# A change to a kernel

A Trainium2 kernel in raw Bass. Each change is traced through the code before it is run; then its result is given, and at the end why.

## The inputs

From the reference program:

~~~python
D_MODEL = 1024
BATCH = 1
SEQ = 256
DEPTH = 2
D_CONV = 256
CONV_WIDTH = 3
D_SSM = 256
SSM_GROUP = 16
N_SSM_GROUPS = D_SSM // SSM_GROUP
SSM_STATE = 64
DT_MIN = 1e-3
DT_MAX = 1e-1
N_Q_HEADS = 8
N_KV_HEADS = 2
HEAD_DIM = 64
D_ATTN = N_Q_HEADS * HEAD_DIM
D_KV = N_KV_HEADS * HEAD_DIM
WINDOW = 128
BLOCK = 128
N_BRANCH = 3
D_FF = 2816
ALPHA = (2 * DEPTH) ** 0.25
BETA = (8 * DEPTH) ** -0.25
LN_EPS = 1e-5
D_IN = 3 * D_CONV + D_SSM + D_ATTN + 2 * D_KV + N_BRANCH * D_MODEL
kernel_name = 'hybrid_gated_conv_s5_swa_macaron_deepnorm'
~~~

The reference program's inputs, by name, type and shape:

~~~text
x: float32 [1, 256, 1024]
ffn1_w_gate: float32 [2, 1024, 2816]
ffn1_w_up: float32 [2, 1024, 2816]
ffn1_w_down: float32 [2, 2816, 1024]
ln1_g: float32 [2, 1024]
ln1_b: float32 [2, 1024]
w_in: float32 [2, 1024, 4864]
conv_w: float32 [2, 3, 256]
conv_b: float32 [2, 256]
ssm_a_re: float32 [2, 16, 64]
ssm_a_im: float32 [2, 16, 64]
ssm_log_dt: float32 [2, 16]
ssm_b_re: float32 [2, 16, 64, 16]
ssm_b_im: float32 [2, 16, 64, 16]
ssm_c_re: float32 [2, 16, 16, 64]
ssm_c_im: float32 [2, 16, 16, 64]
ssm_d: float32 [2, 256]
ssm_w_glu: float32 [2, 256, 256]
attn_sinks: float32 [2, 8]
w_br_conv: float32 [2, 256, 1024]
w_br_ssm: float32 [2, 256, 1024]
w_br_attn: float32 [2, 512, 1024]
w_out: float32 [2, 1024, 1024]
ln2_g: float32 [2, 1024]
ln2_b: float32 [2, 1024]
ffn2_w_gate: float32 [2, 1024, 2816]
ffn2_w_up: float32 [2, 1024, 2816]
ffn2_w_down: float32 [2, 2816, 1024]
ln3_g: float32 [2, 1024]
ln3_b: float32 [2, 1024]
~~~

## The kernel

This version passes the check below. Parts that the changes do not touch are left out, as marked.

~~~python
import math
from contextlib import ExitStack
import concourse.bass as bass
from concourse import mybir
F32 = mybir.dt.float32
F32R = mybir.dt.float32r
BF16 = mybir.dt.bfloat16
ALU = mybir.AluOpType
ACT = mybir.ActivationFunctionType
AX = mybir.AxisListType
P = 128
DEPTH, D, SEQ, DFF = 2, 1024, 256, 2816
KC = D // P
NT = SEQ // P
# ... lines 15 to 17 left out
PAIRS = ((4, 5), (6, 7), (0, 1), (2, 3))
SLOTS = 3
CHUNK = 2048
# ... lines 21 to 24 left out
LAYER_CHUNKS = 2 * FFN_CHUNKS + MIX_CHUNKS
# ... lines 26 to 32 left out
OFF_B, OFF_C, OFF_H, OFF_U, OFF_Q, OFF_K, OFF_G = 0, 256, 512, 768, 1024, 1536, 1792
HD, HEADS = 64, 8
# ... lines 35 to 41 left out
DMAS = [1] * LAYER_CHUNKS
# ... lines 43 to 49 left out
LANDED = [16 * sum(DMAS[_j] for _j in range(_k % SLOTS, _k + 1, SLOTS)) for _k in range(LAYER_CHUNKS)]
LANDED_LAYER = [16 * sum(DMAS[_s::SLOTS]) for _s in range(SLOTS)]
N_LN = 96
ROW_ARE, ROW_AIM, ROW_DT, ROW_CW, ROW_CB, ROW_D, N_SMALL = 0, 16, 32, 48, 60, 64, 68
class Events:
    def __init__(self, sem, layer, before=0, unit=1):
        self.sem, self.layer, self.before, self.unit = sem, layer, before, unit
    def at(self, l, n):
        return l * (self.layer * self.unit) + (n + self.before) * self.unit
# ... lines 59 to 64 left out
def trunk(nc, x, ffn1_w_gate, ffn1_w_up, ffn1_w_down, ln1_g, ln1_b, w_in, conv_w, conv_b,
# ... lines 66 to 69 left out
    with ctx:
# ... lines 71 to 79 left out
        raw = [sb(f"raw{s}", [P, CHUNK]) for s in range(SLOTS)]
        w_hi = [sb(f"w_hi{s}", [P, CHUNK], F32R) for s in range(SLOTS)]
        w_lo = [sb(f"w_lo{s}", [P, CHUNK], F32R) for s in range(SLOTS)]
        xT = sb("xT", [P, KC, 2, SEQ], F32R)
        xtok = sb("xtok", [P, NT, D])
# ... lines 85 to 112 left out
        rot_c, rot_s, first_w_hi, first_w_lo = overlay(
# ... lines 114 to 120 left out
        zero_b, uT = overlay([("zero_b", [P, 512], BF16)], [("uT", [P, 2, SEQ], F32)])
# ... lines 122 to 125 left out
        small_rows = tp[:, 1].rearrange("p a t -> p (a t)")[0:N_SMALL, 0:P]
        dt_rows = tp[:, 1].rearrange("p a t -> p (a t)")[ROW_DT:ROW_DT + 16, P:P + 2]
        lnT = sb("lnT", [P, 6, DEPTH, KC])
        smallT = sb("smallT", [P, N_SMALL])
        sc, bnst, mv, veps, rstd = overlay(
            [("sc", [P, 7, STATE_TILES], F32)],
            [("bnst", [P, NT, 2, 6], F32), ("mv", [P, NT, 2], F32), ("veps", [P, NT], F32), ("rstd", [P, NT], F32)])
# ... lines 133 to 136 left out
        cb_cur = sb("cb_cur", [P, 2])
        d_cur = sb("d_cur", [P, 2])
        ident = sb("ident", [P, P])
        mhalf = sb("mhalf", [P, 1])
        warm = sb("warm", [P, 1])
        ps = ctx.enter_context(nc.psum_tensor("ps", [P, 8, 512], F32))
        hid_dram = nc.dram_tensor("hid_dram", (4, 32, 4, P), F32, kind="Internal").ap()
# ... lines 144 to 151 stand in the diff
        layer_landed = Events(sem("layer_landed"), 7, unit=16)
        glu_landed = Events(sem("glu_landed"), 1, unit=16)
        zeros_made = Events(sem("zeros_made"), 1)
        gb_landed = Events(sem("gb_landed"), 6, unit=16)
        consts_made = sem("consts_made")
        zero_made, ident_made = sem("zero_made"), sem("ident_made")
        rows_made, pro_tp, pro_small = (
            sem("rows_made"), sem("pro_tp"), sem("pro_small"))
        hi_made = Events(sem("hi_made"), LAYER_CHUNKS)
        lo_made = Events(sem("lo_made"), LAYER_CHUNKS, before=SLOTS)
        used = Events(sem("used"), LAYER_CHUNKS, before=SLOTS)
# ... lines 163 to 171 left out
        res_made = Events(sem("res_made"), 3 * NT)
        var_made = Events(sem("var_made"), 3 * NT)
        rstd_made = Events(sem("rstd_made"), 3 * NT)
        xn_made = Events(sem("xn_made"), 3 * 4)
        tp_made = Events(sem("tp_made"), 3 * NT, before=NT)
        tp_upper = Events(sem("tp_upper"), 3 * NT, before=NT)
        xTf_dve = Events(sem("xTf_dve"), 3 * 2)
        xTf_act = Events(sem("xTf_act"), 3 * 6)
        x_hi = Events(sem("x_hi"), 3 * 8, before=8)
        x_lo = Events(sem("x_lo"), 3 * 8, before=8)
# ... lines 182 to 184 left out
        second_hi, second_lo = Events(sem("second_hi"), 3, before=1), Events(sem("second_lo"), 3, before=1)
# ... lines 186 to 233 left out
        def cols(slot):
            return slot[:, :].rearrange("p (c n) -> p c n", c=KC)
        def wide(slot):
            return slot[:, :].rearrange("p (c n) -> p c n", c=2)
        def paired(slot):
            return slot[:, :].rearrange("p (c n) -> p c n", c=4)
        block = ctx.enter_context(nc.Block())
# ... lines 241 to 251 stand in the diff
                slot = k % SLOTS if slot is None else slot
                sp.wait_ge(lo_made.sem, lo_made.at(l, k - SLOTS + 1))
                sp.sem_inc(carried, 1)
                for dst, src in parts(raw[slot]):
                    sp.dma_start(dst, src).then_inc(landed[slot], 16)
            def at_layer(w, l):
                return w[bass.ds(l, 1)].rearrange("a r n -> (a r) n")
            def columns(w, l, c0):
                return lambda r: [(cols(r), at_layer(w, l).rearrange("(c p) n -> p c n", p=P)[:, :, bass.ds(c0, 256)])]
            def gate_up(w_gate, w_up, l, upper, c0):
                def parts(r):
                    for n, w in enumerate((w_gate, w_up)):
                        src = at_layer(w, l).rearrange("(c p) n -> p c n", p=P)
                        yield paired(r)[:, :, n * 256:n * 256 + 256], src[:, 4 * upper:4 * upper + 4, bass.ds(c0, 256)]
                return parts
            def rows(w, l, r0):
                return lambda r: [(wide(r), at_layer(w, l)[bass.ds(r0, 256)].rearrange("(c p) n -> p c n", p=P))]
            def load_norm(l, g, b):
                for n, v in enumerate((g, b)):
                    sp.dma_start(gb[:, n, :], v[bass.ds(l, 1)].to_broadcast([P, D])).then_inc(gb_landed.sem, 16)
            def turn_hidden(l, n):
                sp.wait_ge(blocks_made.sem, blocks_made.at(l, n))
                for a in range(4):
                    sp.dma_start(hid_dram.rearrange("g i a r -> a i g r")[a],
                                 hid_blocks[32 * a:32 * a + 32, :].rearrange("i (g r) -> i g r", g=4)
                                 ).then_inc(blocks_out.sem, 16)
                sp.wait_ge(blocks_out.sem, blocks_out.at(l, n))
                sp.dma_start(hid_turned, hid_dram.rearrange("g i a r -> (g i) (a r)")).then_inc(h_turned.sem, 16)
# ... lines 280 to 294 stand in the diff
                    load(l, k0 + i * 3 - 1, gate_up(w_gate, w_up, l, 1, i * 256), 2)
                    turn_hidden(l, f * (STEPS - 1) + i - 1)
                    load(l, k0 + i * 3, gate_up(w_gate, w_up, l, 0, i * 256), 0)
                    load(l, k0 + i * 3 + 1, rows(w_down, l, i * 256 - 256), 1)
                before_last()
                load(l, k0 + FFN_CHUNKS - 1, rows(w_down, l, DFF - 256))
                turn_hidden(l, (f + 1) * (STEPS - 1))
            def q_columns(l, a):
                def parts(r):
                    src = at_layer(w_in, l).rearrange("(c p) n -> p c n", p=P)
                    for m in range(2):
                        for hf in range(2):
                            c0, to = OFF_Q + (4 * hf + 2 * a + m) * HD, (2 * m + hf) * HD
# ... lines 308 to 318 left out
            def attn_columns(l, half):
                def parts(r):
                    n = slice(512 * half, 512 * half + 512)
                    for hf in range(2):
                        src = at_layer(w_br_attn, l)[hf * 256:hf * 256 + 256]
# ... lines 324 to 331 left out
            for l in range(DEPTH):
                def params():
                    if l:
                        sp.wait_ge(xn_made.sem, xn_made.at(l, 0))
# ... lines 336 to 343 left out
                    sp.dma_start(sinks[:, :], attn_sinks[bass.ds(l, 1)].to_broadcast([P, HEADS])).then_inc(small, 16)
                def norm1():
                    sp.wait_ge(x_made.sem, x_made.at(l, 1))
# ... lines 347 to 349 left out
                def vectors():
                    dma = sp.dma_start
                    dma(dt_rows[:, :], ssm_log_dt.rearrange("l (t g) -> (l t) g", g=2)).then_inc(small_landed, 16)
                    for row, v in ((ROW_ARE, ssm_a_re), (ROW_AIM, ssm_a_im)):
                        dma(small_rows[row:row + 16, :],
                            v.rearrange("l (t g) s -> (l t) (g s)", g=2)).then_inc(small_landed, 16)
                    dma(small_rows[ROW_CW:ROW_CW + 12, :],
                        conv_w.rearrange("l w (c p) -> (l w c) p", p=P)).then_inc(small_landed, 16)
                    for row, v in ((ROW_CB, conv_b), (ROW_D, ssm_d)):
                        dma(small_rows[row:row + 4, :], v.rearrange("l (c p) -> (l c) p", p=P)).then_inc(small_landed, 16)
                    for n, v in enumerate((ln1_g, ln1_b, ln2_g, ln2_b, ln3_g, ln3_b)):
                        dma(ln_rows[16 * n:16 * n + 16, :],
                            v.rearrange("l (c p) -> (l c) p", p=P)).then_inc(small_landed, 16)
# ... lines 363 to 367 left out
                for p in range(GATE_PAIRS):
                    load(l, MIX0 + PAIR0 + 2 * p, gate_pair(l, p, 1))
                    load(l, MIX0 + PAIR0 + 2 * p + 1, gate_pair(l, p, 0))
                    if p == 3:
                        sp.wait_ge(yc_made.sem, yc_made.at(l, 1))
# ... lines 373 to 379 left out
                def norm2():
                    sp.wait_ge(sum_made.sem, sum_made.at(l, 2))
                    load_norm(l, ln2_g, ln2_b)
                def norm3():
                    sp.wait_ge(x_made.sem, x_made.at(l, 3))
                    load_norm(l, ln3_g, ln3_b)
                load_ffn(l, 1, ffn2_w_gate, ffn2_w_up, ffn2_w_down, norm2, nothing, norm3)
            sp.wait_ge(out_made, 1)
            sp.dma_start(out[0, 0:P, :], xtok[:, 0, :]).then_inc(out_stored, 16)
            for h in range(2):
                part = slice(h * 512, h * 512 + 512)
                sp.wait_ge(out_made, 2 + h)
                sp.dma_start(out[0, P:2 * P, part], xtok[:, 1, part]).then_inc(out_stored, 16)
            sp.wait_ge(out_stored, 16 * 3)
        @block.tensor
        def _(pe):
            mm = nc.tensor.matmul
            def take(l, k):
                pe.wait_ge(lo_made.sem, lo_made.at(l, k + 1))
            def project(slot, bank):
# ... lines 400 to 407 left out
                last.then_inc(used.sem, 1)
            def by_token(t, c, hi, lo, o):
                h, w, tok = cols(hi)[:, c, :], cols(lo)[:, c, :], slice(t * P, t * P + P)
# ... lines 411 to 413 left out
            def gate_up(hi, lo, t, c, bank):
                h, w = paired(hi)[:, c % 4, :], paired(lo)[:, c % 4, :]
                o, tok = ps[:, bank, :], slice(t * P, t * P + P)
                mm(o, xT[:, c, 0, tok], h, start=c == UPPER_FIRST[0], stop=False, skip_group_check=True)
                mm(o, xT[:, c, 0, tok], w, start=False, stop=False, skip_group_check=True)
                return mm(o, xT[:, c, 1, tok], h, start=False, stop=c == UPPER_FIRST[-1], skip_group_check=True)
            def first_gate_up(l, norm, t, p):
                pe.wait_ge(x_lo.sem, x_lo.at(l, 8 * norm + 4 * t + p + 1))
                hi, lo = (first_w_hi, first_w_lo) if p < 2 else (w_hi[0], w_lo[0])
                for c in PAIRS[p]:
                    last = gate_up(hi, lo, t, c, t)
                if t and p % 2:
                    last.then_inc(used.sem, 1)
            def accumulate(slot, buf, start=False, stop=False, tiles=range(NT), halves=((0, 1),)):
                h, w = wide(w_hi[slot]), wide(w_lo[slot])
                for t in tiles:
                    for half in halves:
                        for c in range(2):
                            tok = slice(t * P, t * P + P)
                            for left, right, first in ((rows_hi, h, True), (rows_hi, w, False), (rows_lo, h, False)):
                                for n in half:
                                    last = mm(acc[:, t, n, :], left[:, buf, c, tok], right[:, c, n * 512:n * 512 + 512],
                                              start=start and first and c == 0,
                                              stop=stop and left is rows_lo and c == 1, skip_group_check=True)
                        if half == (0,):
                            last.then_inc(acc_done.sem, 1)
                return last
# ... lines 441 to 450 stand in the diff
                    if c == KC - 1:
                        last.then_inc(tp_upper.sem, 1)
                last.then_inc(tp_made.sem, 1)
            def gate_up_by_token(l, f, norm):
                k0 = FFN0[f]
                take(l, k0)
                first_gate_up(l, norm, 0, 0)
                first_gate_up(l, norm, 0, 1)
                pe.wait_ge(second_lo.sem, second_lo.at(l, 2 * f))
                first_gate_up(l, norm, 0, 2)
                transposes(l, norm, 1)
                take(l, k0 + 1)
                first_gate_up(l, norm, 0, 3)
                for p in range(4):
                    first_gate_up(l, norm, 1, p)
            def gate_up_of_input():
# ... lines 467 to 492 stand in the diff
                    gate_up_of_input()
                else:
                    gate_up_by_token(l, f, norm)
                def half(slot, upper):
                    for t in range(NT):
                        for c in range(4 * upper, 4 * upper + 4):
                            last = gate_up(w_hi[slot], w_lo[slot], t, c, 4 + t)
                        if t == 0:
                            first_tile = last
                    last.then_inc(used.sem, 1)
                    return first_tile
                def turn_hidden(n, t, bank):
                    pe.wait_ge(h_made.sem, h_made.at(l, n))
                    for m in range(2):
                        at = m * SEQ + t * P
                        last = nc.tensor.transpose(ps[:, bank, at:at + P], hid[:, m, t * P:t * P + P], ident[:, :])
                    last.then_inc(hT_done.sem, 1)
                def step(i):
                    pe.wait_ge(h_made.sem, h_made.at(l, s0 + i))
                    take(l, k0 + i * 3 - 1)
                    half(2, 1)
                    take(l, k0 + i * 3)
                    return half(0, 0)
# ... lines 516 to 528 stand in the diff
                accumulate(1, 0, start=True).then_inc(used.sem, 1)
                with pe.Fori(2, STEPS - 1) as i:
                    step(i)
                    down(i)
                    accumulate(1, 0).then_inc(used.sem, 1)
                step(STEPS - 1).then_inc(half_used.sem, 1)
                turn_hidden(s0 + STEPS, 0, 6)
# ... lines 536 to 538 left out
                take(l, k0 + FFN_CHUNKS - 1)
                pe.wait_ge(h_lo.sem, h_lo.at(l, s0 + STEPS))
                accumulate(2, 1, stop=True, tiles=(0,), halves=((0,), (1,))).then_inc(acc_done.sem, 1)
                accumulate(1, 0, tiles=(1,)).then_inc(used.sem, 1)
# ... lines 543 to 545 left out
                accumulate(2, 1, stop=True, tiles=(1,), halves=((1,),)).then_inc(used.sem, 1)
            for l in range(DEPTH):
                ffn(l, 0, -1, lambda: transposes(l, 0, 0))
                def first_products(t, p):
                    pe.wait_ge(x_lo.sem, x_lo.at(l, 4 * t + p + 1))
# ... lines 551 to 553 left out
                    if t and p % 2:
                        last.then_inc(used.sem, 1)
# ... lines 556 to 578 left out
                def gate_by_token():
                    take(l, MIX0 + GT)
                    pe.wait_ge(proj_read.sem, proj_read.at(l, GT - 1))
                    slot = (MIX0 + GT) % SLOTS
# ... lines 583 to 585 left out
                    last.then_inc(used.sem, 1)
                def gates_upper(p):
                    take(l, MIX0 + PAIR0 + 2 * p)
                    slot = (MIX0 + PAIR0 + 2 * p) % SLOTS
# ... lines 590 to 593 left out
                    last.then_inc(used.sem, 1)
                def gates_lower(p):
                    take(l, MIX0 + PAIR0 + 2 * p + 1)
                    slot = (MIX0 + PAIR0 + 2 * p + 1) % SLOTS
                    for t in range(NT):
                        for c in range(4):
                            last = gate_up(w_hi[slot], w_lo[slot], t, c, 5 - t)
                        last.then_inc((used if t else tile_done).sem, 1)
# ... lines 602 to 621 left out
                def transpose_probs(S, parts, g0):
                    for g in range(parts):
                        b = (6, 7, 0, 1, 2, 3)[g0 + g]
                        for n in range(4):
                            i = 4 * g + n
                            src = S[:, i // 2, (i % 2) * P:(i % 2) * P + P] if parts == 4 else S[:, i, :]
# ... lines 628 to 697 left out
                def branch(half, y, kc, yc, bank, slot):
                    h, w = paired(w_hi[slot]), paired(w_lo[slot])
                    for t in range(NT):
                        o, tok = ps[:, bank + t, :], slice(t * P, t * P + P)
# ... lines 702 to 707 left out
                def attention(half):
# ... lines 709 to 714 left out
                    branch(half, y_attn, range(4), 0, 2, (MIX0 + ATTN[half]) % SLOTS).then_inc(used.sem, 1)
# ... lines 716 to 723 left out
                def states_out(half):
# ... lines 725 to 729 left out
                    branch(half, y_cs, range(2, 4), 2, 4, (MIX0 + CONV_SSM[half]) % SLOTS).then_inc(used.sem, 1)
# ... lines 731 to 753 left out
                output(0).then_inc(used.sem, 1)
                output(1, (0,))
                turn_sums(1)
                output(1, (1,)).then_inc(used.sem, 1)
                output(2, (0,))
                output(3, (0,), ((0,), (1,))).then_inc(acc_done.sem, 1)
                output(2, (1,)).then_inc(used.sem, 1)
                output(3, (1,), ((0,),))
                transposes(l, 1, 0)
                output(3, (1,), ((1,),)).then_inc(used.sem, 1)
                ffn(l, 1, 1, lambda: transposes(l, 2, 0) if l < DEPTH - 1 else None)
        @block.scalar
        def _(sc_):
            act_ = nc.scalar.activation
            def split(l, k, slot=None, land=None, after=None):
                s = k % SLOTS if slot is None else slot
                n = LANDED[k] if land is None else land
                sc_.wait_ge(landed[s], l * LANDED_LAYER[s] + n)
                sc_.wait_ge(used.sem, used.at(l, (k - SLOTS if after is None else after) + 1))
                nc.scalar.copy(w_hi[s][:, :], raw[s][:, :]).then_inc(hi_made.sem, 1)
            def split_halves(l, stage):
                k = K0[stage] + 1
                sc_.wait_ge(landed[1], l * LANDED_LAYER[1] + LANDED[k])
                sc_.wait_ge(used.sem, used.at(l, k - 1 - SLOTS + 1))
                for n, made in ((slice(0, CHUNK // 2), second_hi), (slice(CHUNK // 2, CHUNK), hi_made)):
                    nc.scalar.copy(w_hi[0][:, n], raw[1][:, n]).then_inc(made.sem, 1)
            def split_first(l, stage):
                sc_.wait_ge(landed[0], l * LANDED_LAYER[0] + LANDED[K0[stage]])
                hi = kv_w_hi if stage == 1 else first_w_hi
                nc.scalar.copy(hi[:, :], raw[0][:, :]).then_inc(hi_made.sem, 1)
# ... lines 784 to 791 left out
            def last_hidden_hi(l, n, t, bank):
                sc_.wait_ge(hT_done.sem, hT_done.at(l, n))
                tok = slice(t * P, t * P + P)
                nc.scalar.copy(rows_hi[:, 1, :, tok], ps[:, bank, :].rearrange("p (m t) -> p m t", m=2)[:, :, tok]
                               ).then_inc(h_hi.sem, 1)
            def discretise(l):
                sc_.wait_ge(in_made.sem, in_made.at(l, 1))
                act_(sc[:, 0, :], in_cur[:, 2, :], ACT.Exp).then_inc(state_act.sem, 1)
                sc_.wait_ge(state_dve.sem, state_dve.at(l, 1))
                act_(st_cur[:, 0], sc[:, 1, :], ACT.Exp).then_inc(state_act.sem, 1)
                sc_.wait_ge(state_dve.sem, state_dve.at(l, 2))
                act_(st_cur[:, 2], sc[:, 2, :], ACT.Sin).then_inc(state_act.sem, 1)
                act_(sc[:, 3, :], sc[:, 2, :], ACT.Sin, scale=0.5).then_inc(state_act.sem, 1)
            def ffn(l, f, ahead):
# ... lines 806 to 812 stand in the diff
                    split(l, k0 + i * 3 + 1, 1, LANDED[k0 + 1] + i * 16)
                    hidden_hi(l, b0 + i)
                    split(l, k0 + i * 3 + 2, 2, LANDED[k0 + 2] + i * 32)
                    silu(l, s0 + i + 1, pair(k0 + i * 3))
                    split(l, k0 + i * 3 + 3, 0, LANDED[k0] + i * 32 + 32)
                step(1)
# ... lines 819 to 822 left out
                split(l, k0 + FFN_CHUNKS - 2)
                hidden_hi(l, b0 + STEPS - 1)
                split(l, k0 + FFN_CHUNKS - 1)
# ... lines 826 to 830 left out
            def x_split(ks, t):
                tok = slice(t * P, t * P + P)
                nc.scalar.copy(xT[:, ks, 0, tok], xTf[:, ks, tok]).then_inc(x_hi.sem, 1)
            def norm(l, norm_):
# ... lines 835 to 842 left out
                sc_.wait_ge(tp_upper.sem, tp_upper.at(l, norm_ * NT + 1))
                evacuate(0, 0, 1)
                evacuate(0, 1, 2)
                sc_.wait_ge(tp_made.sem, tp_made.at(l, norm_ * NT + 1))
                evacuate(0, 2, 3)
                evacuate(0, 3, 4)
                sc_.wait_ge(tp_upper.sem, tp_upper.at(l, norm_ * NT + 2))
                evacuate(1, 0, 5)
                evacuate(1, 1, 6)
                for p in (2, 3):
                    sc_.wait_ge(xTf_dve.sem, xTf_dve.at(l, norm_ * 2 + p - 1))
                    x_split(slice(PAIRS[p][0], PAIRS[p][1] + 1), 1)
            def turn_input():
# ... lines 856 to 876 stand in the diff
                ffn(l, 0, lambda: split_first(l, 1))
                split_halves(l, 1)
                norm(l, 0)
                def bank(k):
                    return ps[:, 4 + k % 2, :]
                def read(k, dst):
                    sc_.wait_ge(used.sem, used.at(l, MIX0 + k + 1))
                    nc.scalar.copy(dst, bank(k).rearrange("p (m t) -> p m t", m=2)).then_inc(proj_read.sem, 1)
                def gate_first(k, src, dst):
                    sc_.wait_ge(used.sem, used.at(l, MIX0 + k + 1))
                    act_(dst, src, ACT.Sigmoid).then_inc(proj_read.sem, 1)
                def gate(p, t):
                    if t:
                        sc_.wait_ge(used.sem, used.at(l, MIX0 + PAIR0 + 2 * p + 2))
                    else:
                        sc_.wait_ge(tile_done.sem, tile_done.at(l, p + 1))
                    act_(gates[:, p + 1, t, :], ps[:, 5 - t, :], ACT.Sigmoid).then_inc(proj_read.sem, 1)
# ... lines 894 to 919 left out
                sc_.wait_ge(used.sem, used.at(l, MIX0 + GS + 1))
# ... lines 921 to 923 left out
                nc.scalar.copy(vz[:, :, 1, HD:P], kv[:, :, P + HD:2 * P]).then_inc(proj_read.sem, 1)
# ... lines 925 to 938 left out
                nc.scalar.copy(kz[HD:P, 1, :], ps[HD:P, 0, 0:SEQ]).then_inc(kz_made.sem, 1)
# ... lines 940 to 956 left out
                act_(esink[:, :, :], esink[:, :, :], ACT.Exp).then_inc(exp_made.sem, 1)
# ... lines 958 to 984 left out
                nc.scalar.copy(y_cs[:, 0:2, 0, :], cv_h[:, :, :]).then_inc(yc_hi.sem, 1)
# ... lines 986 to 992 left out
                act_(sw[:, 0, 0], td[:, 0], ACT.Gelu_apprx_tanh).then_inc(gelu_made.sem, 1)
# ... lines 994 to 996 left out
                act_(td[:, 0], ps[:, 0, :].rearrange("p (m t) -> p m t", m=2), ACT.Sigmoid).then_inc(glu_sig.sem, 1)
                sc_.wait_ge(ys_made.sem, ys_made.at(l, 1))
                nc.scalar.copy(y_cs[:, 2:4, 0, :], td[:, 1]).then_inc(ys_hi.sem, 1)
                split(l, MIX0 + 21)
                def sum_hi_(j):
                    sc_.wait_ge(sT_done.sem, sT_done.at(l, j + 1))
                    if j >= 2:
                        sc_.wait_ge(used.sem, used.at(l, MIX0 + OUT[j - 2] + 1))
# ... lines 1005 to 1024 left out
        def _(pool):
            links = Chain()
            tt, memset = nc.gpsimd.tensor_tensor, nc.gpsimd.memset
            memset(zero_b[:, :], 0.0).then_inc(zero_made, 1)
            memset(ident[:, :], 0.0).then_inc(pool_chain, 1)
# ... lines 1030 to 1042 left out
            def deviations(l, norm_):
                for t in range(NT):
                    pool.wait_ge(var_made.sem, var_made.at(l, norm_ * NT + t + 1))
                    tt(rstd[:, t:t + 1], veps[:, t:t + 1], mhalf[:, :], ALU.pow).then_inc(rstd_made.sem, 1)
            for l in range(DEPTH):
                pool.wait_ge(cur_made.sem, cur_made.at(l, 1))
                n = 1
                while n < SEQ:
                    k = min(STATE_TILES, 512 // n)
                    for t in range(0, STATE_TILES, k):
# ... lines 1053 to 1062 left out
                        tt(rot_c[:, tl, n:2 * n], t0, t1, ALU.subtract).then_inc(pool_chain, 1)
# ... lines 1064 to 1071 left out
                pool.sem_inc(rot_made.sem, 1)
# ... lines 1073 to 1078 left out
        def _(dve):
            links = Chain()
            tt, ts, stt = nc.vector.tensor_tensor, nc.vector.tensor_scalar, nc.vector.scalar_tensor_tensor
            copy = nc.vector.tensor_copy
            def f32(t):
                return t.bitcast(F32)
            def rest(l, k, slot=None):
                s = k % SLOTS if slot is None else slot
                dve.wait_ge(hi_made.sem, hi_made.at(l, k + 1))
                tt(w_lo[s][:, :], raw[s][:, :], f32(w_hi[s][:, :]), ALU.subtract).then_inc(lo_made.sem, 1)
            def rest_halves(l, stage):
                k = K0[stage] + 1
                def half(lower):
                    if lower:
                        dve.wait_ge(hi_made.sem, hi_made.at(l, k + 1))
                    else:
                        dve.wait_ge(second_hi.sem, second_hi.at(l, stage))
                    n, made = (slice(CHUNK // 2, CHUNK), lo_made) if lower else (slice(0, CHUNK // 2), second_lo)
                    tt(w_lo[0][:, n], raw[1][:, n], f32(w_hi[0][:, n]), ALU.subtract).then_inc(made.sem, 1)
                return half
            def rest_first(l, stage, between=None):
                dve.wait_ge(hi_made.sem, hi_made.at(l, K0[stage] + 1))
# ... lines 1101 to 1105 left out
                last.then_inc(lo_made.sem, 1)
# ... lines 1107 to 1112 left out
            def blocks_turned(l, n):
                dve.wait_ge(h_made.sem, h_made.at(l, n))
                nc.vector.transpose(hid_blocks.rearrange("p (g b j) -> p g b j", g=4, b=4),
                                    hid[:, :, :].rearrange("p m (t g j) -> p g (m t) j", t=NT, g=4)
                                    ).then_inc(blocks_made.sem, 1)
            def hidden_lo(l, n):
                dve.wait_ge(h_hi.sem, h_hi.at(l, n))
                tt(rows_lo[:, 0].rearrange("p m (t a j) -> p (m t) a j", t=NT, a=4), hid_by_row,
                   f32(rows_hi[:, 0]).rearrange("p m (t a j) -> p (m t) a j", t=NT, a=4), ALU.subtract
                   ).then_inc(h_lo.sem, 1)
            def last_hidden_lo(l, n, t, bank):
                dve.wait_ge(h_hi.sem, h_hi.at(l, n))
                tok = slice(t * P, t * P + P)
                tt(rows_lo[:, 1, :, tok], ps[:, bank, :].rearrange("p (m t) -> p m t", m=2)[:, :, tok],
# ... lines 1127 to 1135 stand in the diff
                    hidden_lo(l, s0 + i)
                    rest(l, k0 + i * 3 + 2, 2)
                    hidden(l, s0 + 1 + i)
                    blocks_turned(l, s0 + 1 + i)
                    rest(l, k0 + i * 3 + 3, 0)
                step(1)
                if early:
# ... lines 1143 to 1157 left out
            def x_rest(l, norm_, t, p):
                dve.wait_ge(x_hi.sem, x_hi.at(l, norm_ * 8 + 4 * t + p + 1))
                ks, tok = slice(PAIRS[p][0], PAIRS[p][1] + 1), slice(t * P, t * P + P)
                tt(xT[:, ks, 1, tok], xTf[:, ks, tok], f32(xT[:, ks, 0, tok]), ALU.subtract).then_inc(x_lo.sem, 1)
            def norm(l, norm_, k, scale, second=None, final=False, gap=None):
# ... lines 1163 to 1168 left out
                def deviation(t):
                    dve.wait_ge(dve_chain, links.next())
                    dve.sem_inc(carried, 1)
# ... lines 1172 to 1174 left out
                def normalise(t, at):
                    dve.wait_ge(rstd_made.sem, rstd_made.at(l, norm_ * NT + t + 1))
                    ts(xtok[:, t, at], xtok[:, t, at], mv[:, t, 0:1], rstd[:, t:t + 1], ALU.subtract, ALU.mult
                       ).then_inc(xn_made.sem, 1)
                def centred(t):
# ... lines 1180 to 1182 left out
                    dve.wait_ge(rstd_made.sem, rstd_made.at(l, norm_ * NT + t + 1))
# ... lines 1184 to 1186 left out
                def residual_stats(t, h, wait, between=None):
# ... lines 1188 to 1191 left out
                    if h:
                        dve.wait_ge(res_made.sem, res_made.at(l, norm_ * NT + t + 1))
# ... lines 1194 to 1197 left out
                def last_used():
                    dve.wait_ge(used.sem, used.at(l, k + 1))
# ... lines 1200 to 1242 left out
                if final:
                    centred(1)
                    finished(1, slice(0, D // 2))
                    finished(1, slice(D // 2, D))
            def turned(l, norm_):
                dve.wait_ge(tp_made.sem, tp_made.at(l, norm_ * NT + 2))
                for p in (2, 3):
                    for c in PAIRS[p]:
                        last = ts(xTf[:, c, P:2 * P], ps[:, 4, c * P:c * P + P],
                                  ln_cur[:, 2 * (norm_ % 3), c:c + 1], ln_cur[:, 2 * (norm_ % 3) + 1, c:c + 1],
                                  ALU.mult, ALU.add)
                    last.then_inc(xTf_dve.sem, 1)
                    x_rest(l, norm_, 1, p - 2)
# ... lines 1256 to 1280 stand in the diff
                copy(smallT[:, :], ps[:, 7, P:P + N_SMALL]).then_inc(pro_small, 1)
                dve.wait_ge(pro_small, 1)
            def scaled_back(l, norm_):
                dve.wait_ge(gb_landed.sem, gb_landed.at(l, 2 * norm_ + 2))
                dve.wait_ge(tp_made.sem, tp_made.at(l, norm_ * NT + NT))
                gain, shift = (gb[:, n, :].rearrange("p (o d) -> p o d", o=1).to_broadcast([P, NT, D]) for n in (0, 1))
                tt(xtok[:, :, :], xtok[:, :, :], gain, ALU.mult).then_inc(dve_chain, 1)
                dve.wait_ge(dve_chain, links.next())
                tt(xtok[:, :, :], xtok[:, :, :], shift, ALU.add).then_inc(x_made.sem, 1)
# ... lines 1290 to 1300 stand in the diff
                    copy(ln_cur[:, :, :], lnT[:, :, bass.ds(l, 1), :].rearrange("p n a c -> p n (a c)"))
                    copy(cw_cur[:, :, :].rearrange("p w c -> p (w c)"), smallT[:, bass.ds(l * 6 + ROW_CW, 6)])
                    copy(cb_cur[:, :], smallT[:, bass.ds(l * 2 + ROW_CB, 2)])
                    copy(d_cur[:, :], smallT[:, bass.ds(l * 2 + ROW_D, 2)])
                    states = smallT[:, 0:ROW_CW].rearrange("p (n l t) -> p n l t", n=3, l=DEPTH)
                    copy(in_cur[:, :, :], states[:, :, bass.ds(l, 1), :].rearrange("p n a t -> p n (a t)")
                         ).then_inc(in_made.sem, 1)
                def discretise():
# ... lines 1309 to 1318 left out
                    dve.wait_ge(dve_chain, after(ts(sc[:, 5, :], sc[:, 5, :], ROUND, None, ALU.subtract)))
# ... lines 1320 to 1331 left out
                    copy(rot_s[:, :, 0], sin).then_inc(cur_made.sem, 1)
                    tt(sc[:, 6, :], mag, sin, ALU.mult)
                    dve.wait_ge(dve_chain, after(tt(sc[:, 5, :], mag, cos, ALU.mult)))
                    dve.wait_ge(dve_chain, after(ts(sc[:, 5, :], sc[:, 5, :], 1.0, None, ALU.subtract)))
# ... lines 1336 to 1360 left out
                def early():
                    currents()
                    if not l:
                        dve.sem_inc(x_made.sem, 1)
# ... lines 1365 to 1376 left out
                def turn_in(q):
# ... lines 1378 to 1386 left out
                    tt(sw[:, q % 2, 1], td[:, :, 1, :], tp[:, :, 0, :], ALU.subtract).then_inc(dve_chain, 1)
# ... lines 1388 to 1400 left out
                def scaled_scores(S, n, bank, keys):
# ... lines 1402 to 1404 left out
                    src = ps[:, bank:bank + HEADS * k // 512, :].rearrange("p b (h k) -> p (b h) k", k=k)
                    stt(S[:, :, :], src, HD ** -0.5, band, ALU.mult, ALU.add).then_inc(s_made.sem, 1)
                def attn_rest(n, blk):
                    dve.wait_ge(ya_hi.sem, ya_hi.at(l, n))
                    tok = slice(blk * P, blk * P + P)
                    tt(y_attn[:, :, 1, tok], ps[:, 3, :].rearrange("p (m q) -> p m q", m=4),
                       f32(y_attn[:, :, 0, tok]), ALU.subtract).then_inc(ya_lo.sem, 1)
# ... lines 1412 to 1417 left out
                def chunk_done(k):
                    return used.sem, used.at(l, MIX0 + k + 1)
# ... lines 1420 to 1422 left out
                def sum_rest(j):
                    dve.wait_ge(sum_hi.sem, sum_hi.at(l, j + 1))
                    bank = (0, 1, 6, 7)[j]
                    tt(rows_lo[:, j % 2], ps[:, bank, :].rearrange("p (m t) -> p m t", m=2), f32(rows_hi[:, j % 2]),
                       ALU.subtract).then_inc(sum_lo.sem, 1)
# ... lines 1428 to 1488 left out
                tt(y_cs[:, 0:2, 1, :], cv_h[:, :, :], f32(y_cs[:, 0:2, 0, :]), ALU.subtract).then_inc(yc_lo.sem, 1)
# ... lines 1490 to 1500 left out
                tt(y_cs[:, 2:4, 1, :], td[:, 1], f32(y_cs[:, 2:4, 0, :]), ALU.subtract).then_inc(ys_lo.sem, 1)
# ... lines 1502 to 1553 left out
~~~

## The check

Each version is built for the chip and then run in the instruction-level simulator with its race detector on. The run must end, and the outputs must be finite and agree with the reference within bounds. A version can fail by a data race, a semaphore race, a deadlock, NaN or inf, wrong values, a read of memory that it has not written, or a refusal by the build. The simulator fills memory that was never written with NaN and refuses most reads of bytes that still belong to an earlier tile.

## Change 1, to the kernel above

~~~diff
--- before.py
+++ after.py
@@ -144,8 +144,10 @@
         acc = ps[:, 0:4, :].rearrange("p (t h) n -> p t h n", t=NT)
         def sem(name):
             return ctx.enter_context(nc.semaphore(name))
-        x_landed = [sem(f"x_landed{t}") for t in range(NT)]
-        first_landed = [sem(f"first_landed{c}") for c in range(2)]
+        x_upper = [sem(f"x_upper{t}") for t in range(NT)]
+        x_lower = sem("x_lower")
+        first_landed, second_landed = sem("first_landed"), sem("second_landed")
+        third_hi, third_lo = sem("third_hi"), sem("third_lo")
         first_hi, first_lo = sem("first_hi"), sem("first_lo")
         small_landed, out_stored = sem("small_landed"), sem("out_stored")
         landed = [sem(f"landed{s}") for s in range(SLOTS)]
@@ -241,11 +243,15 @@
         @block.sync
         def _(sp):
             first = [w[0].rearrange("(c p) n -> p c n", p=P) for w in (ffn1_w_gate, ffn1_w_up)]
-            sp.dma_start(xtok[:, 0, :], x[0, 0:P, :]).then_inc(x_landed[0], 16)
-            for c in range(2):
-                for n in range(2):
-                    sp.dma_start(paired(raw[0])[:, c, n * 256:n * 256 + 256], first[n][:, 4 + c, 0:256]
-                                 ).then_inc(first_landed[c], 16)
+            def first_columns_of(c0, n, slot):
+                for i in range(2):
+                    yield (paired(raw[slot])[:, c0 % 4:c0 % 4 + n, i * 256:i * 256 + 256], first[i][:, c0:c0 + n, 0:256])
+            def load_upper(t):
+                sp.dma_start(xtok[:, t, D // 2:D], x[0, t * P:t * P + P, D // 2:D]).then_inc(x_upper[t], 16)
+            load_upper(0)
+            for dst, src in first_columns_of(4, 2, 0):
+                sp.dma_start(dst, src).then_inc(first_landed, 16)
+            load_upper(1)
             sp.sem_inc(lo_made.sem, SLOTS)
             sp.sem_inc(used.sem, SLOTS)
             def load(l, k, parts, slot=None):
@@ -280,15 +286,18 @@
             def load_ffn(l, f, w_gate, w_up, w_down, after_two, after_step, before_last):
                 k0 = FFN0[f]
                 if l == 0 and f == 0:
-                    load(l, k0, lambda r: [(paired(r)[:, 2:4, n * 256:n * 256 + 256], first[n][:, 6:8, 0:256])
-                                           for n in range(2)])
-                    sp.dma_start(xtok[:, 1, :], x[0, P:2 * P, :]).then_inc(x_landed[1], 16)
+                    load(l, k0, lambda r: first_columns_of(6, 2, 0))
+                    sp.dma_start(xtok[:, :, 0:D // 2], x[0].rearrange("(t p) d -> p t d", p=P)[:, :, 0:D // 2]
+                                 ).then_inc(x_lower, 16)
+                    for dst, src in first_columns_of(0, 2, 1):
+                        sp.dma_start(dst, src).then_inc(second_landed, 16)
+                    load(l, k0 + 1, lambda r: first_columns_of(2, 2, 1))
                 else:
                     load(l, k0, gate_up(w_gate, w_up, l, 1, 0))
-                load(l, k0 + 1, gate_up(w_gate, w_up, l, 0, 0))
+                    load(l, k0 + 1, gate_up(w_gate, w_up, l, 0, 0))
                 load(l, k0 + 2, gate_up(w_gate, w_up, l, 1, 256))
+                load(l, k0 + 3, gate_up(w_gate, w_up, l, 0, 256))
                 after_two()
-                load(l, k0 + 3, gate_up(w_gate, w_up, l, 0, 256))
                 load(l, k0 + 4, rows(w_down, l, 0))
                 after_step()
                 with sp.Fori(2, STEPS) as i:
@@ -441,10 +450,7 @@
             def transposes(l, norm, t):
                 b = 6 - 2 * t
                 for c in UPPER_FIRST:
-                    if l == 0 and norm < 0:
-                        if c == 4:
-                            pe.wait_ge(x_landed[t], 16)
-                    elif c % 4 == 0:
+                    if c % 4 == 0:
                         pe.wait_ge(xn_made.sem, xn_made.at(l, norm * 4 + 2 * t + (1 if c else 2)))
                     last = nc.tensor.transpose(ps[:, b + c // 4, (c % 4) * P:(c % 4) * P + P],
                                                xtok[:, t, c * P:c * P + P], ident[:, :])
@@ -467,26 +473,56 @@
                 def zeros(n):
                     for _ in range(n):
                         mm(ps[:, 1, :], zero_b[:, 0:P], zero_b[:, :], start=True, stop=True, skip_group_check=True)
+                def turn(t, upper):
+                    for c in range(4):
+                        k = 4 * upper + c
+                        last = nc.tensor.transpose(ps[:, 6 - 2 * t + upper, c * P:c * P + P],
+                                                   xtok[:, t, k * P:k * P + P], ident[:, :])
+                    last.then_inc((tp_upper if upper else tp_made).sem, 1)
                 pe.wait_ge(zero_made, 1)
-                zeros(8)
+                zeros(6)
                 pe.wait_ge(ident_made, 1)
-                transposes(0, -1, 0)
-                zeros(9)
-                pe.wait_ge(x_lo.sem, x_lo.at(0, -8 + 1))
-                for c in PAIRS[0]:
+                pe.wait_ge(x_upper[0], 16)
+                turn(0, 1)
+                zeros(3)
+                pe.wait_ge(x_upper[1], 16)
+                turn(1, 1)
+                zeros(2)
+                pe.wait_ge(x_lo.sem, 1)
+                for c in (4, 5):
                     pe.wait_ge(first_lo, c - 3)
                     gate_up(first_w_hi, first_w_lo, 0, c, 0)
-                transposes(0, -1, 1)
-                take(0, 0)
-                first_gate_up(0, -1, 0, 1)
-                first_gate_up(0, -1, 1, 0)
-                first_gate_up(0, -1, 1, 1)
+                pe.wait_ge(x_lo.sem, 2)
+                for c in (4, 5):
+                    gate_up(first_w_hi, first_w_lo, 1, c, 1)
+                pe.wait_ge(x_lower, 16)
+                turn(0, 0)
+                turn(1, 0)
+                pe.wait_ge(first_lo, 3)
+                for c in (6, 7):
+                    if c == 7:
+                        take(0, 0)
+                    for t in range(NT):
+                        last = gate_up(first_w_hi, first_w_lo, t, c, t)
+                last.then_inc(used.sem, 1)
                 pe.wait_ge(second_lo.sem, second_lo.at(0, 0))
-                first_gate_up(0, -1, 0, 2)
-                take(0, 1)
-                first_gate_up(0, -1, 0, 3)
-                first_gate_up(0, -1, 1, 2)
-                first_gate_up(0, -1, 1, 3)
+                for upper in range(2):
+                    if upper:
+                        take(0, 1)
+                    for t in range(NT):
+                        pe.wait_ge(x_lo.sem, 3 + t)
+                        for c in (2 * upper, 2 * upper + 1):
+                            last = gate_up(w_hi[0], w_lo[0], t, c, t)
+                last.then_inc(used.sem, 1)
+            def third_of_input():
+                pe.wait_ge(third_lo, 1)
+                for part in range(2):
+                    if part:
+                        take(0, 2)
+                    for t in range(NT):
+                        for c in (4 + 2 * part, 5 + 2 * part):
+                            last = gate_up(w_hi[2], w_lo[2], t, c, 4 + t)
+                last.then_inc(used.sem, 1)
             def ffn(l, f, norm, turn):
                 k0, s0 = FFN0[f], f * (STEPS + 1)
                 if l == 0 and f == 0:
@@ -516,13 +552,15 @@
                 def down(i):
                     take(l, k0 + i * 3 + 1)
                     pe.wait_ge(h_lo.sem, h_lo.at(l, s0 + i))
-                take(l, k0 + 2)
-                half(2, 1)
                 if l == 0 and f == 0:
+                    third_of_input()
                     pe.wait_ge(rows_made, 1)
                     nc.tensor.transpose(ps[:, 7, 0:N_LN], ln_rows, ident[0:N_LN, 0:N_LN])
                     nc.tensor.transpose(ps[:, 7, P:P + N_SMALL], small_rows, ident[0:N_SMALL, 0:N_SMALL]
                                         ).then_inc(pro_tp, 1)
+                else:
+                    take(l, k0 + 2)
+                    half(2, 1)
                 take(l, k0 + 3)
                 half(0, 0)
                 down(1)
@@ -806,7 +844,12 @@
                 k0, s0, b0 = FFN0[f], f * (STEPS + 1), f * (STEPS - 1)
                 def pair(k):
                     return used.sem, used.at(l, k + 1)
-                split(l, k0 + 2)
+                if l == 0 and f == 0:
+                    sc_.wait_ge(landed[2], LANDED[2])
+                    nc.scalar.copy(w_hi[2][:, 0:CHUNK // 2], raw[2][:, 0:CHUNK // 2]).then_inc(third_hi, 1)
+                    nc.scalar.copy(w_hi[2][:, CHUNK // 2:CHUNK], raw[2][:, CHUNK // 2:CHUNK]).then_inc(hi_made.sem, 1)
+                else:
+                    split(l, k0 + 2)
                 silu(l, s0 + 1, pair(k0 + 1), 0)
                 split(l, k0 + 3)
                 def step(i):
@@ -856,21 +899,25 @@
                 def cast(t, upper):
                     made = tp_upper if upper else tp_made
                     ks, tok = (slice(4, KC) if upper else slice(0, 4)), slice(t * P, t * P + P)
-                    sc_.wait_ge(made.sem, made.at(0, t - NT + 1))
+                    sc_.wait_ge(made.sem, t + 1)
                     nc.scalar.copy(xT[:, ks, 0, tok], ps[:, 6 - 2 * t + upper, :].rearrange("p (c n) -> p c n", c=4)
-                                   ).then_inc(x_hi.sem, 2)
+                                   ).then_inc(x_hi.sem, 1)
                 sc_.wait_ge(zero_made, 1)
-                nc.scalar.copy(warm[:, :], zero_b[:, 0:1])
+                act_(warm[:, :], zero_b[:, 0:1], ACT.Silu)
                 cast(0, 1)
+                sc_.wait_ge(first_landed, 32)
                 for c in range(2):
-                    sc_.wait_ge(first_landed[c], 32)
                     nc.scalar.copy(paired(first_w_hi)[:, c, :], paired(raw[0])[:, c, :]).then_inc(first_hi, 1)
+                cast(1, 1)
                 sc_.wait_ge(landed[0], LANDED[0])
                 nc.scalar.copy(paired(first_w_hi)[:, 2:4, :], paired(raw[0])[:, 2:4, :]).then_inc(hi_made.sem, 1)
                 cast(0, 0)
-                cast(1, 1)
                 cast(1, 0)
-                split_halves(0, 0)
+                sc_.wait_ge(second_landed, 32)
+                nc.scalar.copy(w_hi[0][:, 0:CHUNK // 2], raw[1][:, 0:CHUNK // 2]).then_inc(second_hi.sem, 1)
+                sc_.wait_ge(landed[1], LANDED[1])
+                nc.scalar.copy(w_hi[0][:, CHUNK // 2:CHUNK], raw[1][:, CHUNK // 2:CHUNK]).then_inc(hi_made.sem, 1)
+                sc_.sem_inc(x_hi.sem, 4)
             for l in range(DEPTH):
                 if l == 0:
                     turn_input()
@@ -1127,9 +1174,14 @@
                    f32(rows_hi[:, 1, :, tok]), ALU.subtract).then_inc(h_lo.sem, 1)
             def ffn(l, f, early=None, late=None, second_step=None):
                 k0, s0 = FFN0[f], f * (STEPS + 1)
-                rest(l, k0 + 2)
+                if l == 0 and f == 0:
+                    third_of_input()
+                else:
+                    rest(l, k0 + 2)
                 hidden(l, s0 + 1, 0)
                 blocks_turned(l, s0 + 1)
+                if l == 0 and f == 0:
+                    rows_of_vectors()
                 rest(l, k0 + 3)
                 def step(i):
                     rest(l, k0 + i * 3 + 1, 1)
@@ -1256,25 +1308,39 @@
                 x_rest(l, norm_, 1, 2)
                 x_rest(l, norm_, 1, 3)
             def turn_input():
-                def low(t, upper):
+                def low(t, upper, n):
                     ks, tok = (slice(4, KC) if upper else slice(0, 4)), slice(t * P, t * P + P)
-                    dve.wait_ge(x_hi.sem, x_hi.at(0, 4 * t - (6 if upper else 4)))
+                    dve.wait_ge(x_hi.sem, n)
                     tt(xT[:, ks, 1, tok], ps[:, 6 - 2 * t + upper, :].rearrange("p (c n) -> p c n", c=4),
-                       f32(xT[:, ks, 0, tok]), ALU.subtract).then_inc(x_lo.sem, 2)
-                low(0, 1)
+                       f32(xT[:, ks, 0, tok]), ALU.subtract).then_inc(x_lo.sem, 1)
+                def low_first(c):
+                    return tt(paired(first_w_lo)[:, c, :], paired(raw[0])[:, c, :], f32(paired(first_w_hi)[:, c, :]),
+                              ALU.subtract)
+                low(0, 1, 1)
                 for c in range(2):
                     dve.wait_ge(first_hi, c + 1)
-                    tt(paired(first_w_lo)[:, c, :], paired(raw[0])[:, c, :], f32(paired(first_w_hi)[:, c, :]), ALU.subtract
-                       ).then_inc(first_lo, 1)
+                    low_first(c).then_inc(first_lo, 1)
+                low(1, 1, 2)
                 dve.wait_ge(hi_made.sem, hi_made.at(0, 1))
-                tt(paired(first_w_lo)[:, 2:4, :], paired(raw[0])[:, 2:4, :], f32(paired(first_w_hi)[:, 2:4, :]), ALU.subtract
-                   ).then_inc(lo_made.sem, 1)
-                low(0, 0)
-                low(1, 1)
-                low(1, 0)
+                low_first(2).then_inc(first_lo, 1)
+                low_first(3).then_inc(lo_made.sem, 1)
+                low(0, 0, 3)
+                low(1, 0, 4)
+                dve.sem_inc(x_lo.sem, 4)
                 second = rest_halves(0, 0)
                 second(0)
                 second(1)
+            def third_of_input():
+                for n, made, then in ((slice(0, CHUNK // 2), (third_hi, 1), third_lo),
+                                      (slice(CHUNK // 2, CHUNK), (hi_made.sem, hi_made.at(0, 3)), lo_made.sem)):
+                    dve.wait_ge(*made)
+                    tt(w_lo[2][:, n], raw[2][:, n], f32(w_hi[2][:, n]), ALU.subtract).then_inc(then, 1)
+            def rows_of_vectors():
+                dve.wait_ge(small_landed, 16 * 12)
+                for g in range(2):
+                    last = copy(small_rows[ROW_DT:ROW_DT + 16, g * HD:g * HD + HD],
+                                dt_rows[:, g:g + 1].to_broadcast([16, HD]))
+                last.then_inc(rows_made, 1)
             def vectors():
                 dve.wait_ge(pro_tp, 1)
                 copy(lnT[:, :, :, :].rearrange("p n l c -> p (n l c)"), ps[:, 7, 0:N_LN])
@@ -1290,11 +1356,6 @@
             for l in range(DEPTH):
                 if l == 0:
                     turn_input()
-                    dve.wait_ge(small_landed, 16 * 12)
-                    for g in range(2):
-                        last = copy(small_rows[ROW_DT:ROW_DT + 16, g * HD:g * HD + HD],
-                                    dt_rows[:, g:g + 1].to_broadcast([16, HD]))
-                    last.then_inc(rows_made, 1)
                 def currents():
                     if l == 0:
                         vectors()
~~~

### Trace

1. The hunks in order.
 - Semaphores: `x_landed`, `first_landed[c]` go. `x_upper[t]`, `x_lower`, `first_landed`, `second_landed`, `third_hi`, `third_lo` come.
 - SP opening: upper half of `xtok` tile 0, columns 4,5 into `raw[0]`, upper half of tile 1.
 - `load_ffn`: chunks 0 and 1 of the first FFN are cut up; `load(k0 + 3)` now precedes `after_two()` everywhere.
 - PE `transposes` loses its input case. `gate_up_of_input` gets `turn` and a new order on banks 0,1,4-7; `third_of_input` replaces `half(2, 1)` once.
 - ACT: chunk 2 split by halves; new `cast` order; `x_hi` padded by `sem_inc`.
 - DVE: `third_of_input`, `rows_of_vectors` moved after the first hidden, `low` rewritten, `x_lo` padded.

2. Does `raw` receive all weights? `c0 % 4` gives rows 0:2 for c0=4, 2:4 for 6, 0:2 for 0, 2:4 for 2. Columns 4-7 fill `raw[0]` and 0-3 fill `raw[1]`. `0:CHUNK // 2` is rows 0,1 of the four 512-wide rows, so each half split matches its DMA pair.
 Each pair is two DMAs, so `first_landed` and `second_landed` reach 32. `load(0)` contributes two DMAs to `landed[0]`, as its old lambda did; `load(1)` contributes two to `landed[1]`, as `gate_up` did. The `LANDED` values still hold.

3. Does `xtok` arrive before each read? Upper halves: PE waits `x_upper[0]` or `x_upper[1]` at 16 before `turn(t, 1)`. Lower halves: one DMA, 16, awaited before `turn(0, 0)`. The later DVE use of `xtok` follows these through PE, ACT and DVE. No printed use of `x_landed` remains.

4. PSUM. `turn` uses bank `6 - 2 * t + upper`: (0,upper)=7, (1,upper)=5, (0,lower)=6, (1,lower)=4. `zeros` use bank 1, all issued before `gate_up` for t=1. Each `low` waits for its `cast`, so ACT and DVE do not read one bank together.
 Accumulation runs c=4,5,6,7,0,1,2,3 per bank; bank 0 and bank 1 each begin at c=4, the order the old `PAIRS` gave.
 Third chunk: banks 4,5 are rewritten at c=4. Their last readers are `low(1, 1)` and `low(1, 0)`; PE has by then awaited `third_lo`, whose instruction follows them on DVE, a strict FIFO engine in the Trainium skill's page on the TensorE. Bank 7's transposes wait `rows_made`, still later on DVE.

5. Weight counts. `first_lo`: c=4 awaits 1, c=5 awaits 2, c=6 awaits 3; `low_first(3)` raises `lo_made` from 3 to 4 and `take(0, 0)` at c=7 awaits 4. `second_lo.at(0, 0)` is 1, from `second(0)`. `take(0, 1)` awaits 5, from `second(1)`; `take(0, 2)` awaits 6, from the second half of `third_of_input`. `hi_made` goes 1, 2, 3, matched by the waits at 1, 2 and 3. `used` gets one increment after chunk 0, one after chunk 1, one after chunk 2.
 Does `split(l, k0 + 3)` overwrite `w_hi[0]` while chunk 1 is read there? Its own wait covers only chunk 0, but `silu(l, s0 + 1, pair(k0 + 1), 0)` is issued just before and is given `used.at(0, 2)`, as in the old order.

6. Transpose and input counts. `tp_upper` and `tp_made` each gain 2, equal to `before=NT`; casts wait 1 and 2. `x_hi`: four casts add 4 and `sc_.sem_inc(x_hi.sem, 4)` makes 8, equal to `before=8`. `x_lo`: four plus four, likewise. The later `x_rest` wait at 9 is the first real one.

7. Can the padding meet an early wait? The Trainium skill's PSUM page says that a sequencer instruction's increment may fire when earlier engine instructions are only dispatched.
 For `x_lo`: PE waits 1 and 2 before `turn(1, 0)`; DVE reaches its padding only after `x_hi` is at least 4, and ACT reaches both `cast(1, 0)` and its padding after `tp_made` 2. So waits 1 and 2 are over. Waits 3 and 4 come after PE's wait on `second_lo`, set by `second(0)`, queued behind `low(1, 0)` on a FIFO engine. These close.
 For `x_hi`: DVE waits 3 and 4. ACT issues `cast(0, 0)`, `cast(1, 0)`, waits `second_landed` and `landed[1]`, two copies, then the padding. If both DMAs are already in, the padding could be issued while `cast(1, 0)` is running, and DVE's wait for 4 could be met early. DMA time normally separates them: the chunk 1 DMAs come behind the `x_lower` DMA that `turn` awaits. No semaphore closes this one; it turns on whether the increment is ordered behind the same engine's earlier ones, and the printed lines do not settle that.

8. Deadlock through the moved loads? `load(3)` awaits `lo_made` 4, from `low_first(3)`, which depends on nothing later on SP. The vectors then load: 1+2+1+2+6 = 12 DMAs, matching `16 * 12`. DVE `rows_of_vectors` follows `hidden` and `blocks_turned`, which need the gate-up of chunks 0 and 1, finished on PE before `rows_made` is awaited. `rest(k0 + 3)` follows the rows on DVE, and PE's `take(k0 + 3)` follows the transposes. No ring.
 In other FFNs `load(k0 + 3)` awaits `lo_made` of chunk k0+1; the norm loads in `after_two` serve `scaled_back`, which itself waits for `tp_made`. Its calling place is left out; the printed lines show no ring.

9. Do `small_rows` survive the later copy? They lie in `tp[:, 1]`. The first hidden could already run beside the old transposes, since it needs only `used` of chunk 1, so the delay adds no clear new overlap; the overlay lines are left out.

10. Operands: `act_(warm, zero_b, ACT.Silu)` reads bf16 SBUF after `zero_made`; Silu is among the functions of the Trainium skill's ScalarE page. Three more semaphores in all; new DMAs have contiguous last dims and 128 partitions on the SBUF side.

11. Weighing. Weights, banks, counts and waits close with real numbers. The riskiest new access is DVE's read of `xT` after `x_hi` 4 while ACT pads the same semaphore; in program order `cast(1, 0)` increments first, and the chunk 1 loads stand between. A semaphore race there is possible rather than certain, so a pass is the likelier outcome.

Verdict before the run: it passes the check (chance of passing: 66 in 100).

### Result

The version failed with a semaphore race.

~~~text
SemaphoreRace: Activation (I-4227) increments semaphore 144:x_hi from 4 to 8 and is not ordered after DVE (I-5437)'s wait for it >= 3, which can be met by Activation (I-4220) (incremented it to 3) and also by this update: on hardware the wait may pass after either.
~~~

## Trying a fix

Step 7 found it for the wait at 4; the message names the wait at 3, in `low(0, 0, 3)`. The padding must follow all four cast increments, so ACT should await `x_hi` 4 first. The `x_lo` padding likewise lacks order behind `low(1, 0, 4)`; it gets the same wait.

~~~diff
--- before.py
+++ after.py
@@ -918,4 +918,5 @@
                 sc_.wait_ge(landed[1], LANDED[1])
                 nc.scalar.copy(w_hi[0][:, CHUNK // 2:CHUNK], raw[1][:, CHUNK // 2:CHUNK]).then_inc(hi_made.sem, 1)
+                sc_.wait_ge(x_hi.sem, 4)
                 sc_.sem_inc(x_hi.sem, 4)
             for l in range(DEPTH):
@@ -1327,4 +1328,5 @@
                 low(0, 0, 3)
                 low(1, 0, 4)
+                dve.wait_ge(x_lo.sem, 4)
                 dve.sem_inc(x_lo.sem, 4)
                 second = rest_halves(0, 0)
~~~

Each padding now comes after the four increments that the waits at 1 to 4 count, so it can meet none of them early. Both new waits rest only on instructions already issued by the same engine, so no ring arises, and both totals stay 8. The remaining risk is a second fault behind this one, most likely around the moved `rows_of_vectors` and its overlaid `small_rows`. Chance of passing: 80 in 100.

The patched version passed the check.

The run confirms that the two waits together pass; the patched version was not run on a chip. The `x_hi` wait cures the fault and keeps the change's order of casts. ACT gives up issuing its padding before `cast(1, 0)` has finished. The `x_lo` wait is more order than needed, since step 7 had closed its waits; it stops DVE issuing `second(0)` before `low(1, 0, 4)` has finished. No run tested either hunk alone. The printed lines show no further place to mend.

## Why change 1 failed

For a wait for at least a count, an increment that it did not count is safe when ordered after the wait, or after the increments that the wait counted. The message reports the first kind of order as missing; the passing run bears out the second.

Before the change there was no padding: each `cast` carried `then_inc(x_hi.sem, 2)`, so only copies in queue order raised the count. By the sequencer rule in step 7, if the loads had already landed, `low(0, 0, 3)` could on a chip read `xT` before `cast(0, 0)` had written it, and read PSUM bank 6 beside that cast.

The trace in hindsight. Step 7 quoted the right line and the right sequencer rule, then wrote "DMA time normally separates them" and said that the printed lines do not settle the order. Timing orders nothing for the checker, and landed loads say nothing of whether a cast has finished. The step also tested only the wait for 4. Step 4 says that each `low` waits for its `cast`, so that ACT and DVE do not read one bank together; with the padding able to meet the wait for 3, that does not hold for `low(0, 0, 3)`.

Listing the ACT waits between `cast(0, 0)` and `sc_.sem_inc(x_hi.sem, 4)` settles it before the run: none depends on `low(0, 0, 3)`, and none awaits the casts' own increments. Step 11 then ranked an unclosed race below a pass. The patched version adds exactly such a wait.

Step 8 misnames a chunk: `lo_made.at(l, k - SLOTS + 1)` with `k = k0 + 3` awaits chunk k0, not k0+1, which does not change its conclusion. The `x_lo` part of step 7 holds.

To carry over. When a change tops up a semaphore with a bare `sem_inc` after counted engine increments, check for every earlier wait on it whether some semaphore or an explicit drain orders the top-up after that wait, or after the increments that the wait counted; a likely DMA delay does neither.
